# Earlier first products of the up projection, and a chosen allocation order for the down-projection pool

A Trainium2 kernel in Tile, reviewed for correctness before it was run.

## The reference

~~~python
import jax, jax.numpy as jnp
from jax import lax
import numpy as np
D_MODEL = 1024
BATCH = 1
SEQ = 1024
DEPTH = 1
GRID_W = 64
CTX_LEN = 256
RET_HEADS = 8
RET_QK_DIM = 64
RET_V_DIM = 128
RET_QK_WIDTH = RET_HEADS * RET_QK_DIM
RET_V_WIDTH = RET_HEADS * RET_V_DIM
CHUNK = 128
ROPE_BASE = 10000.0
FOURIER_GROUPS = 4
FOURIER_GROUP_DIM = 128
FOURIER_WIDTH = FOURIER_GROUPS * FOURIER_GROUP_DIM
Q_OFF = 0
K_OFF = Q_OFF + RET_QK_WIDTH
V_OFF = K_OFF + RET_QK_WIDTH
G_OFF = V_OFF + RET_V_WIDTH
F_OFF = G_OFF + RET_V_WIDTH
IN_COLS = F_OFF + FOURIER_WIDTH
N_BRANCHES = 2
FFN_DIM = 2816
CONV_W = 3
N_MOD = 6
EPS = 1e-6
kernel_name = "hybrid_retention_fourier_convffn_dit_block"
def rms_norm(x, w):
    x32 = x.astype(jnp.float32)
    y = x32 * lax.rsqrt(jnp.mean(x32 * x32, axis=-1, keepdims=True) + EPS)
    return (y * w.astype(jnp.float32)).astype(x.dtype)
def modulate(h, shift, scale):
    return h * (1 + scale) + shift
def split_heads(t, n_heads):
    b, l, w = t.shape
    return t.reshape(b, l, n_heads, w // n_heads).transpose(0, 2, 1, 3)
def rope_2d(t, row, col):
    n_freq = RET_QK_DIM // 4
    inv = ROPE_BASE ** (-jnp.arange(n_freq, dtype=jnp.float32) / n_freq)
    ang = jnp.concatenate([row[:, None] * inv, col[:, None] * inv], axis=-1)
    cos, sin = jnp.cos(ang), jnp.sin(ang)
    half = RET_QK_DIM // 2
    t1, t2 = t[..., :half], t[..., half:]
    return jnp.concatenate([t1 * cos - t2 * sin, t1 * sin + t2 * cos], axis=-1).astype(t.dtype)
def log_gamma(a):
    return -jnp.exp(a.astype(jnp.float32))
def chunk_retention(q, k, v, a, s0):
    b, h, l, dk = q.shape
    dv = v.shape[-1]
    n = l // CHUNK
    lg = log_gamma(a)
    qc = q.reshape(b, h, n, CHUNK, dk)
    kc = k.reshape(b, h, n, CHUNK, dk)
    vc = v.reshape(b, h, n, CHUNK, dv)
    pos = jnp.arange(CHUNK, dtype=jnp.float32)
    diff = pos[:, None] - pos[None, :]
    intra_decay = jnp.where(diff >= 0, jnp.exp(lg[:, None, None] * jnp.maximum(diff, 0.0)), 0.0)
    scores = jnp.einsum('bhncd,bhnsd->bhncs', qc, kc) * intra_decay[None, :, None]
    intra = jnp.einsum('bhncs,bhnse->bhnce', scores, vc)
    k_dec = kc * jnp.exp(lg[:, None] * (CHUNK - 1 - pos))[None, :, None, :, None]
    kv = jnp.einsum('bhnsd,bhnse->nbhde', k_dec, vc)
    chunk_decay = jnp.exp(lg * CHUNK)[None, :, None, None]
    def step(s, kv_n):
        return chunk_decay * s + kv_n, s
    s_final, s_prev = lax.scan(step, s0.astype(jnp.float32), kv)
    q_dec = qc * jnp.exp(lg[:, None] * (pos + 1))[None, :, None, :, None]
    inter = jnp.einsum('bhncd,nbhde->bhnce', q_dec, s_prev)
    return (intra + inter).reshape(b, h, l, dv), s_final
def retention_state(k, v, a):
    l = k.shape[2]
    lg = log_gamma(a)
    w = jnp.exp(lg[:, None] * (l - 1 - jnp.arange(l, dtype=jnp.float32)))
    return jnp.einsum('bhld,bhle,hl->bhde', k, v, w)
def bidir_retention(q, k, v, a_f, a_b, s_f0, s_b0):
    o_f, s_f = chunk_retention(q, k, v, a_f, s_f0)
    o_b, s_b = chunk_retention(jnp.flip(q, 2), jnp.flip(k, 2), jnp.flip(v, 2), a_b, s_b0)
    return o_f + jnp.flip(o_b, 2), s_f, s_b
def ret_readout(o, g, w_o):
    mu = jnp.mean(o, axis=-1, keepdims=True)
    var = jnp.mean(jnp.square(o - mu), axis=-1, keepdims=True)
    o = (o - mu) * lax.rsqrt(var + EPS)
    b, h, l, dv = o.shape
    o = o.transpose(0, 2, 1, 3).reshape(b, l, h * dv).astype(g.dtype)
    return (o * jax.nn.silu(g)) @ w_o
def fourier_mix(f, w_f):
    b, l, _ = f.shape
    fg = f.reshape(b, l, FOURIER_GROUPS, FOURIER_GROUP_DIM).astype(jnp.float32)
    z = jnp.fft.fft2(fg, axes=(1, 3), norm='ortho').real
    return z.reshape(b, l, FOURIER_WIDTH).astype(f.dtype) @ w_f
def merge_branches(h, ret_d, four_d, w_bg, b_bg, w_out):
    gates = jax.nn.sigmoid(h @ w_bg + b_bg)
    g_r, g_f = jnp.split(gates, N_BRANCHES, axis=-1)
    return (g_r * ret_d + g_f * four_d) @ w_out
def depthwise_conv3(u, w, b):
    up = jnp.pad(u, ((0, 0), (1, 1), (0, 0)))
    return up[:, :-2] * w[0] + up[:, 1:-1] * w[1] + up[:, 2:] * w[2] + b
def conv_ffn(h, w_up, conv_w, conv_b, w_down):
    u = depthwise_conv3(h @ w_up, conv_w, conv_b)
    a, val = jnp.split(u, 2, axis=-1)
    return (jax.nn.gelu(a) * val) @ w_down
def split_proj(p):
    return (p[..., Q_OFF:K_OFF], p[..., K_OFF:V_OFF], p[..., V_OFF:G_OFF],
            p[..., G_OFF:F_OFF], p[..., F_OFF:IN_COLS])
def setup_inputs(seed: int = 0) -> dict:
    key = jax.random.key(seed)
    ks = jax.random.split(key, 24)
    def nrm(k, shape, scale):
        return jax.random.normal(k, shape, jnp.float32) * scale
    d = D_MODEL
    base_decay = jnp.log(-jnp.log1p(-(2.0 ** (-5.0 - jnp.arange(RET_HEADS, dtype=jnp.float32)))))
    return {
        "x": nrm(ks[0], (BATCH, SEQ, d), 1.0),
        "c": nrm(ks[1], (BATCH, d), 1.0),
        "ctx": nrm(ks[2], (BATCH, CTX_LEN, d), 1.0),
        "c_ctx": nrm(ks[3], (d,), 1.0),
        "w_mod": nrm(ks[4], (DEPTH, d, N_MOD * d), 0.5 * d ** -0.5),
        "b_mod": nrm(ks[5], (DEPTH, N_MOD * d), 0.01),
        "norm1_w": 1.0 + nrm(ks[6], (DEPTH, d), 0.05),
        "w_in": nrm(ks[7], (DEPTH, d, IN_COLS), d ** -0.5),
        "ret_decay_f": base_decay[None] + nrm(ks[8], (DEPTH, RET_HEADS), 0.1),
        "ret_decay_b": base_decay[None] + nrm(ks[9], (DEPTH, RET_HEADS), 0.1),
        "w_ret_out": nrm(ks[10], (DEPTH, RET_V_WIDTH, d), RET_V_WIDTH ** -0.5),
        "w_four_out": nrm(ks[11], (DEPTH, FOURIER_WIDTH, d), FOURIER_WIDTH ** -0.5),
        "w_branch_gate": nrm(ks[12], (DEPTH, d, N_BRANCHES * d), d ** -0.5),
        "b_branch_gate": nrm(ks[13], (DEPTH, N_BRANCHES * d), 0.01),
        "w_out": nrm(ks[14], (DEPTH, d, d), d ** -0.5),
        "norm2_w": 1.0 + nrm(ks[15], (DEPTH, d), 0.05),
        "w_up": nrm(ks[16], (DEPTH, d, 2 * FFN_DIM), d ** -0.5),
        "conv_w": nrm(ks[17], (DEPTH, CONV_W, 2 * FFN_DIM), CONV_W ** -0.5),
        "conv_b": nrm(ks[18], (DEPTH, 2 * FFN_DIM), 0.01),
        "w_down": nrm(ks[19], (DEPTH, FFN_DIM, d), FFN_DIM ** -0.5),
        "final_norm_w": 1.0 + nrm(ks[20], (d,), 0.05),
    }
def reference(x, c, ctx, c_ctx, w_mod, b_mod, norm1_w, w_in, ret_decay_f, ret_decay_b,
              w_ret_out, w_four_out, w_branch_gate, b_branch_gate, w_out, norm2_w,
              w_up, conv_w, conv_b, w_down, final_norm_w):
    b, l, _ = x.shape
    rows = l // GRID_W
    row = jnp.repeat(jnp.arange(rows, dtype=jnp.float32), GRID_W)
    col = jnp.tile(jnp.arange(GRID_W, dtype=jnp.float32), rows)
    q_scale = RET_QK_DIM ** -0.5
    silu_c = jax.nn.silu(c)
    silu_cc = jax.nn.silu(c_ctx)
    xc = ctx
    for layer in range(DEPTH):
        last = layer == DEPTH - 1
        wi = w_in[layer]
        a_f, a_b = ret_decay_f[layer], ret_decay_b[layer]
        mod = silu_c @ w_mod[layer] + b_mod[layer]
        sh1, sc1, g1, sh2, sc2, g2 = [m[:, None, :] for m in jnp.split(mod, N_MOD, axis=-1)]
        mc = jnp.split(silu_cc @ w_mod[layer] + b_mod[layer], N_MOD)
        h = modulate(rms_norm(x, norm1_w[layer]), sh1, sc1)
        hc = modulate(rms_norm(xc, norm1_w[layer]), mc[0], mc[1])
        if last:
            kc = split_heads(hc @ wi[:, K_OFF:V_OFF], RET_HEADS)
            vc = split_heads(hc @ wi[:, V_OFF:G_OFF], RET_HEADS)
            s_f = retention_state(kc, vc, a_f)
            s_b = retention_state(jnp.flip(kc, 2), jnp.flip(vc, 2), a_b)
        else:
            qc, kc, vc, gc, fc = split_proj(hc @ wi)
            qc = split_heads(qc, RET_HEADS) * q_scale
            kc = split_heads(kc, RET_HEADS)
            vc = split_heads(vc, RET_HEADS)
            zeros = jnp.zeros((b, RET_HEADS, RET_QK_DIM, RET_V_DIM), jnp.float32)
            oc, s_f, s_b = bidir_retention(qc, kc, vc, a_f, a_b, zeros, zeros)
            yc = merge_branches(hc, ret_readout(oc, gc, w_ret_out[layer]),
                                fourier_mix(fc, w_four_out[layer]),
                                w_branch_gate[layer], b_branch_gate[layer], w_out[layer])
            xc = xc + mc[2] * yc
            hc2 = modulate(rms_norm(xc, norm2_w[layer]), mc[3], mc[4])
            xc = xc + mc[5] * conv_ffn(hc2, w_up[layer], conv_w[layer], conv_b[layer], w_down[layer])
        q, k, v, g, f = split_proj(h @ wi)
        q = rope_2d(split_heads(q, RET_HEADS), row, col) * q_scale
        k = rope_2d(split_heads(k, RET_HEADS), row, col)
        v = split_heads(v, RET_HEADS)
        o, _, _ = bidir_retention(q, k, v, a_f, a_b, s_f, s_b)
        y = merge_branches(h, ret_readout(o, g, w_ret_out[layer]),
                           fourier_mix(f, w_four_out[layer]),
                           w_branch_gate[layer], b_branch_gate[layer], w_out[layer])
        x = x + g1 * y
        h2 = modulate(rms_norm(x, norm2_w[layer]), sh2, sc2)
        x = x + g2 * conv_ffn(h2, w_up[layer], conv_w[layer], conv_b[layer], w_down[layer])
    return rms_norm(x, final_norm_w)
_drawn_inputs = setup_inputs
def setup_inputs(seed=0):
    import zlib
    import numpy as np
    out = dict(_drawn_inputs(seed))
    spreads = {}
    factors = {'b_mod': 4.894, 'norm1_w': 4.289, 'b_branch_gate': 33.104, 'norm2_w': 3.36, 'conv_b': 8.0}
    for name, (base, spread) in spreads.items():
        noise = np.random.default_rng([zlib.crc32(name.encode()), seed]).standard_normal(out[name].shape)
        drawn = base * np.exp(spread * noise) if base else spread * noise
        out[name] = __import__('jax').numpy.asarray(drawn.astype(out[name].dtype))
    for name, factor in factors.items():
        out[name] = (out[name] * factor).astype(out[name].dtype)
    return out
~~~

## The kernel before

This version passed the check below.

Parts that the change does not touch are left out, as marked.

~~~python
from contextlib import ExitStack
import concourse.bass as bass
import concourse.tile as tile
from concourse import mybir
from concourse.masks import make_identity
from concourse._compat import with_exitstack
F32 = mybir.dt.float32
F32R = mybir.dt.float32r
I32 = mybir.dt.int32
AF = mybir.ActivationFunctionType
ALU = mybir.AluOpType
PSUM = bass.MemoryType.PSUM
DRAM = bass.MemoryType.DRAM
P = 128
D = 1024
L = 1024
LC = 256
KD = D // P
NT = L // P
H = 8
QK = 64
FF = 2816
NF = FF // P
NH = NF // 2
EPS = 1e-6
GRID_W = 64
T4 = 17
ONACT = (1,1,0,0)
MODS = (2, 2, 2, 2)
ONPOOL = (3,5)
SPLIT_U = ((1, 0),)
LOG2E = 1.4426950408889634
MAGIC = 12582912.0
LN2_HI = -0.693359375
LN2_LO = 2.12194440e-4
EXP_C = [1.0, 0.5, 1.0 / 6, 1.0 / 24, 1.0 / 120, 1.0 / 720, 1.0 / 5040]
@with_exitstack
def tile_block(ctx: ExitStack, tc: tile.TileContext, a: dict, out: bass.AP):
    nc = tc.nc
    V, S, T, G = nc.vector, nc.scalar, nc.tensor, nc.gpsimd
    dma = nc.sync.dma_start
    def tt(out, in0, in1, op):
        V.tensor_tensor(out=out, in0=in0, in1=in1, op=op)
    def tsc(out, in0, s1, op0, s2=None, op1=None):
        if op1 is None:
            V.tensor_scalar(out=out, in0=in0, scalar1=s1, scalar2=None, op0=op0)
        else:
            V.tensor_scalar(out=out, in0=in0, scalar1=s1, scalar2=s2, op0=op0, op1=op1)
    def stt(out, in0, s, in1, op0, op1):
        V.scalar_tensor_tensor(out=out, in0=in0, scalar=s, in1=in1, op0=op0, op1=op1)
    ADD, SUB, MUL = ALU.add, ALU.subtract, ALU.mult
    const = ctx.enter_context(tc.tile_pool(name="const", bufs=1))
    wps = ctx.enter_context(ExitStack())
    wp = wps.enter_context(tc.tile_pool(name="wp", bufs=2, side="right"))
    ops = ctx.enter_context(ExitStack())
    ap = ops.enter_context(tc.tile_pool(name="ap", bufs=4))
    dr = ctx.enter_context(tc.tile_pool(name="dr", bufs=1, space=DRAM))
    ident = const.tile([P, P], F32, name="ident")
    make_identity(nc, ident)
    silrow = const.tile([P, D], F32, name="silrow")
    modc = const.tile([P, 4, KD], F32, name="modc")
    sel = const.tile([P, 2], F32, name="sel")
    bmodc = const.tile([P, 6, KD], F32, name="bmodc")
    norms = const.tile([P, 2, KD], F32, name="norms")
    a1 = const.tile([P, KD, 2], F32, name="a1")
    b1 = const.tile([P, KD, 2], F32, name="b1")
    a2 = const.tile([P, KD], F32, name="a2")
    b2 = modc[:, 2, :]
    bbg = const.tile([P, 16], F32, name="bbg")
    convw = const.tile([P, 2 * NF, 3], F32, name="convw")
    convb = const.tile([P, 2 * NF], F32, name="convb")
    mhalf = const.tile([P, 4], F32, name="mhalf")
    epsc = const.tile([P, 1], F32, name="epsc")
    ycx = silrow[:, :LC]
    ones = const.tile([P, 256], F32, name="ones")
    V.memset(mhalf, -0.5)
    V.memset(epsc, EPS)
    r_d = dr.tile([H, P, L], F32, name="r_d")
    sr_d = dr.tile([KD, P, L], F32, name="sr_d")
    t_d = dr.tile([KD, P, L], F32, name="t_d")
    g_d = [dr.tile([1, L], F32, name=f"g_d{i}") for i in range(2)]
# ... lines 82 to 84 left out
    def wload(w, i, name, scale=None, pool=None):
        hi, lo = ((pool or wp).tile([P, 2048], F32R, tag=f"w{n}", name=f"{name}{i}{n}") for n in ("hi", "lo"))
        for s in range(2):
            raw = wp.tile([P, 1024], F32, tag="wraw", bufs=3, name=f"{name}{i}r{s}")
            dma(raw, w[i, s])
            if scale is not None:
                tt(raw, raw, scale, MUL)
            c = slice(s * 1024, s * 1024 + 1024)
            split(hi[:, c], lo[:, c], raw)
        return hi, lo
    def wload_k(w, i, name, k=KD, scale=None, pool=None):
        return view(wload(w, i, name, scale, pool), "p (k n) -> p k n", k=k)
    def mm3(o, l, r, first, last):
# ... lines 98 to 104 left out
    ALL = slice(None)
# ... lines 106 to 108 left out
    pr = [pst.enter_context(tc.tile_pool(name="pr0", bufs=2, space=PSUM))]
    kps = ctx.enter_context(ExitStack())
    kp = kps.enter_context(tc.tile_pool(name="kp", bufs=1, space=PSUM))
    rcount = [0]
    def mmt(name):
        return pm[0].tile([P, 1024], F32, tag="mm", name=name)
    halves = []
    def half():
        if not halves:
            for i in (0, 1):
                ps = rt(f"half{i}")
                halves.extend((ps[:, :256], ps[:, 256:]))
        halves.append(halves.pop(0))
        return halves[-1]
    pm = []
    def rt(name):
        rcount[0] += 1
        return pr[rcount[0] % len(pr)].tile([P, 512], F32, tag="r", name=name)
    def mod_cols(pool, sil, w, j):
        ps = half()
        for s in range(2):
            raw = pool.tile([P, 1024], F32, tag="mraw", bufs=8, name=f"m1_{j}r{s}")
            dma(raw, w[j, s])
            for q in range(4):
                T.matmul(ps[32 * q:32 * q + 32, :], sil[:, 4 * s + q, :], raw[:, blk(q, 256)],
                         start=(s == 0), stop=(s == 1), tile_position=(0, 32 * q))
        rows = pool.tile([P, 256], F32, tag="mrows", bufs=2, name=f"m1_{j}rows")
# ... lines 136 to 142 left out
    def mod_dot(i):
        raw = wp.tile([P, 1024], F32, tag="wraw", bufs=3, name=f"mt{i}")
        dma(raw, a["wmT"][i])
        q, j = divmod(i, KD)
        acc = const.tile([P, 2], F32, tag="modh", bufs=2, name=f"mh{i}")
        for h in range(2):
            c = blk(h, 512)
            V.scalar_tensor_tensor(out=raw[:, c], in0=raw[:, c], scalar=1.0, in1=silrow[:, c], op0=MUL, op1=MUL,
                                   accum_out=acc[:, h:h + 1])
        stt(modc[:, q, j:j + 1], acc[:, 0:1], acc[:, 1:2], bmodc[:, 2 + q, j:j + 1], ADD, ADD)
        if j == KD - 1:
            if q == 1:
                stt(a2, modc[:, 1, :], 1.0, norms[:, 1, :], ADD, MUL)
            elif q != 2:
                ps = rt(f"gt{q}")
                T.transpose(out=ps[0:KD, 0:P], in_=modc[:, q, :], identity=ident)
                row = const.tile([KD, P], F32, tag="grow", name=f"gr{q}")
                S.copy(row, ps[0:KD, 0:P])
                dma(g_d[q // 3].rearrange("a (k p) -> (a k) p", p=P), row)
    def t2(pool, name, n=512, dt=F32, tag="t2"):
        return pool.tile([P, 512], dt, tag=tag, bufs=T2[tag], name=name)[:, :n]
# ... lines 164 to 176 left out
    def rstd_bc(pool, slices, n, name, y=None):
# ... lines 178 to 186 left out
        if y is None:
            y = pool.tile([P, n], F32, name=f"y{name}")
# ... lines 189 to 206 left out
    hT = [tuple(ap.tile([P, KD, 512], F32R, tag="A", name=f"h{t}{n}") for n in "hl") for t in range(2)]
    T2 = {"t2": 5}
    with tc.tile_pool(name="sp", bufs=1) as sp:
        xh = [sp.tile([P, KD, 512], F32, name=f"xh{t}") for t in range(2)]
        ccs = sp.tile([P, KD, 2], F32, name="ccs")
        sil = sp.tile([P, KD, 32], F32, name="sil")
# ... lines 213 to 216 left out
        V.memset(ones[:, 128:256], 1.0 / 32)
        w0 = [None] * KD
        groups = [(g // 2, blk(g % 2, 256), (2 * g, 2 * g + 1)) for g in range(4)]
        def load_x(g):
# ... lines 221 to 226 left out
        w0t = [tuple(wp.tile([P, 4, 512], F32R, tag=f"w{n}", name=f"w0{i}{n}") for n in ("hi", "lo")) for i in range(2)]
        def load_w0(q):
            raw = wp.tile([P, 1024], F32, tag="wraw", bufs=3, name=f"w0r{q}")
            dma(raw, a["w_qkv0"][q // 2, q % 2])
            raw = raw.rearrange("p (k n) -> p k n", k=2)
            for k in range(2):
                w0[2 * q + k] = pick(w0t[q // 2], ALL, 2 * (q % 2) + k)
            ks = slice(2 * (q % 2), 2 * (q % 2) + 2)
            split(w0t[q // 2][0][:, ks], w0t[q // 2][1][:, ks], raw)
        def k_step(k, n, ps):
            mm3(ps, pick(hT[n // 4], ALL, k, blk(n % 4)), w0[k], k == 0, k == KD - 1)
# ... lines 238 to 251 left out
        psk = [kp.tile([P, 512], F32, name=f"pk{n}") for n in range(6)]
# ... lines 253 to 277 left out
        for k in range(1, KD):
# ... lines 279 to 287 left out
            if k == 4:
                cs = [sp.tile([P, 4, 256], F32, tag="mraw", bufs=8, name=f"cs{i}") for i in range(2)]
# ... lines 290 to 305 left out
    with tc.tile_pool(name="rp", bufs=1) as rp:
        def t4(name, shape=(4, 256), dt=F32):
            return rp.tile([P, *shape], dt, tag="t4", bufs=T4, name=name)
# ... lines 309 to 311 left out
        s0_all = rp.tile([P, H, P], F32, name="s0_all")
        dec = rp.tile([P, 32], F32, name="dec")
        lg = rp.tile([P, 32], F32, name="lg")
        expc = rp.tile([P, 6], F32, name="expc")
        ropec = rp.tile([P, NT, 2, 32], F32, name="ropec")
        decm = rp.tile([P, 4, P], F32, name="decm")
        sm = rp.tile([P, 56], F32, name="sm")
        smx = rp.tile([P, 56], F32, name="smx")
# ... lines 320 to 323 left out
        def decay_tables(p):
            x = t2(rp, f"dx{p}", tag="t2b")
            tab = rp.tile([P, 4, P], F32, tag="tab", bufs=1, name=f"tab{p}")
# ... lines 327 to 374 left out
        def retention(p, qkr, vt, tab, sg):
# ... lines 376 to 412 left out
            for t in range(2):
# ... lines 414 to 418 left out
                for i in range(2):
# ... lines 420 to 428 left out
                    st = rp.tile([P, 4, 6], F32, tag="st", bufs=2, name=f"st{h}{t}")
                    mv = rp.tile([P, 4, 2], F32, tag="mv", bufs=2, name=f"mv{h}{t}")
                    rs = rp.tile([P, 4], F32, tag="rst", bufs=2, name=f"rst{h}{t}")
                    nm = rp.tile([P, 4], F32, tag="nm", bufs=2, name=f"nm{h}{t}")
# ... lines 433 to 469 left out
        pm.append(pst.enter_context(tc.tile_pool(name="pm", bufs=2, space=PSUM)))
        pr.append(pst.enter_context(tc.tile_pool(name="pr1", bufs=2, space=PSUM)))
# ... lines 472 to 494 left out
        def run_mods(n):
            for _ in range(min(n, len(mods))):
                mod_dot(mods.pop(0))
        retention(0, qkr, vt, tab, sg)
        for p in range(1, 4):
# ... lines 500 to 533 left out
    with tc.tile_pool(name="zp", bufs=1) as zp, tc.tile_pool(name="fp", bufs=1) as fp:
        z = tuple(zp.tile([P, 4, L], F32R, name=f"z{n}") for n in "hl")
        fourc = zp.tile([P, 1664], F32, name="fourc")
        cdft = zp.tile([P, 129], F32, name="cdft")
        x64 = zp.tile([P, 5, 4], F32, name="x64")
        dma(fourc, a["fourc"])
        dma(cdft, a["cdft"])
        def spectra(g, ps, X):
            f = fp.tile([P, L], F32, tag="f", name=f"f{g}")
            S.copy(f, ps)
            eo = fp.tile([P, L], F32, tag="eo", name=f"eo{g}")
            F = fp.tile([P, L], F32, tag="F", name=f"F{g}")
# ... lines 546 to 561 left out
            C, SN = cdft[:, 0:65], cdft[:, 65:129]
# ... lines 563 to 577 left out
        OC, OS, DC, DS, DD, EC, ES = 0, 512, 1024, 1152, 1280, 1408, 1536
# ... lines 579 to 582 left out
        def transform(pr_, X):
# ... lines 584 to 593 left out
            q = fp.tile([P, 512], F32, tag="q", bufs=1, name=f"q{pr_}")
            S.copy(q, pn)
            zf = fp.tile([P, L + 1], F32, tag="zf", bufs=1, name=f"zf{pr_}")
# ... lines 597 to 604 left out
        def nyquist():
# ... lines 606 to 612 left out
            zn = tuple(fp.tile([P, L], F32R, tag=t, name=f"zn{t}")[0:4] for t in ("eo", "F"))
# ... lines 614 to 623 left out
        for i in range(2):
            w = wload_k(a["w_f"], i, "wf")
            X = fp.tile([P, 9, P], F32, tag="X", name=f"X{i}")
# ... lines 627 to 635 left out
        place(zn)
        wfo = None
        for i in range(4):
            w = wload_k(a["w_bg"], 4 + i, "wbf")
            if i % 2 == 0:
                wfo = wload_k(a["w_four"], i // 2, "wfo", 4, pool=zp)
            ss = [fp.tile([P, L], F32, tag="s", bufs=2, name=f"s{2 * i + j}") for j in range(2)]
# ... lines 643 to 654 left out
                dma(t_d[m], ss[j])
                run_mods(MODS[3])
    pst.close()
    pr[:] = [ctx.enter_context(tc.tile_pool(name="px", bufs=8, space=PSUM, reuse_waits="tile"))]
    x2_d = [dr.tile([P, L], F32, name=f"x2_d{n}") for n in range(NT)]
    h_d = [dr.tile([P, L], F32, name=f"h_d{n}") for n in range(4)]
    p_d = [[dr.tile([P, 512], F32, name=f"p_d{q}_{j}") for j in range(NH)] for q in range(7)]
    bp = ops.enter_context(tc.tile_pool(name="bp", bufs=3, reuse_waits="tile"))
    def big(pool, name):
        return pool.tile([P, KD, 512], F32R, tag="A" if pool is ap else "B", name=name)
    def pair(pool, name):
        return pool.tile([P, 2, 4, 512], F32R, tag="A" if pool is ap else "B", name=name)
    def load_r(t):
        r = tuple(big(ap, f"r{t}{n}") for n in "hl")
        for q in range(4):
            raw = wp.tile([P, 1024], F32, tag="wraw", bufs=3, name=f"rraw{t}{q}")
            raw = raw.rearrange("p (h n) -> p h n", h=2)
            hs = slice(2 * q, 2 * q + 2)
            dma(raw, r_d[hs, :, blk(t, 512)].rearrange("h p n -> p h n"))
            split(r[0][:, hs, :], r[1][:, hs, :], raw)
        return r
    def sum_sq(junk, src, ss, i):
        S.activation(junk, src, AF.Square, accum_out=ss[:, i:i + 1])
    def rms_rstd(ss):
        tt(ss[:, 0:1], ss[:, 0:1], ss[:, 1:2], ADD)
        tsc(ss[:, 0:1], ss[:, 0:1], 1.0 / D, MUL, EPS, ADD)
        G.tensor_tensor(out=ss[:, 0:1], in0=ss[:, 0:1], in1=mhalf[:, 0:1], op=ALU.pow)
        return ss[:, 0:1]
    def ssq(name):
        return const.tile([P, 2], F32, tag="ssq", bufs=8, name=f"ssq{name}")
    hops = {}
    order = [j + NH * e for j in range(NH) for e in range(2)]
    wops = {}
    bank = {}
    def chain(ps, x, y, first):
        for k in range(4):
            for l, r in ((0, 0), (0, 1), (1, 0)):
                T.matmul(ps, x[:, l, k], y[:, r, k], start=(first and k == 0 and l + r == 0),
                         stop=(k == 3 and l == 1), skip_group_check=True)
    def wop(i, name, src):
        t = fw.tile([P, 2, 4, P], F32R, tag="op", bufs=8, name=f"w{name}{i}")
        split(t[:, 0], t[:, 1], src)
        wops[i, name] = t
    def up_load(i, s):
        raw = fw.tile([P, 2, 4, P], F32, tag="raw", bufs=3, name=f"u{i}r{s}")
        dma(raw.rearrange("p a k n -> p (a k n)"), a["w_up"][i, s])
        wops[i, s] = raw
    def up_prep0(i):
        up_load(i, 0)
        wop(i, "b11", wops[i, 0][:, 0])
        wop(i, "b21", wops[i, 0][:, 1])
    def up_first(i):
        bank[i, "x"], bank[i, "z"] = rt(f"x{i}"), rt(f"z{i}")
        chain(bank[i, "x"], wops[i, "b11"], hops["a11"], True)
        chain(bank[i, "z"], wops[i, "b21"], hops["a12"], True)
    with tc.tile_pool(name="mp", bufs=2, reuse_waits="tile") as mp:
        g1 = mp.tile([P, L], F32, tag="g1", bufs=1, name="g1")
        dma(g1, g_d[0].partition_broadcast(P))
        def xn(name, shape=(2, 512)):
            return mp.tile([P, *shape], F32, tag="xn", bufs=6, name=name)
        def wo_mm(ps, y, w, q, n):
            for k in range(4):
                mm3(ps, pick(y, ALL, 4 * q + k, blk(n)), pick(w, ALL, k), k + q == 0, k + q == 4)
        def wo_out(ps, d, i, ss):
            tt(ps, ps, g1[:, blk(i, 512)], MUL)
            tt(d, d, ps, ADD)
            sum_sq(ps, d, ss, i)
        xrs = {}
        def norm(t, n, acc, ss):
            dma(x2_d[4 * t + n], acc)
            xrs[t, n] = xn(f"xr{t}{n}", (L,))
            S.mul(xrs[t, n], acc, rms_rstd(ss))
        def hops_out(t, n):
            xr = xrs.pop((t, n))
            hv = xn(f"hv{t}{n}", (KD, P))
            for h in range(2):
                ps = rt(f"tr{t}{n}{h}")
                for k in range(4):
                    T.transpose(out=ps[:, blk(k)], in_=xr[:, blk(4 * h + k)], identity=ident)
                for k in range(4):
                    m, b = (v[:, 4 * h + k:4 * h + k + 1] for v in (a2, b2))
                    if k % 2:
                        tsc(hv[:, 4 * h + k], ps[:, blk(k)], m, MUL, b, ADD)
                    else:
                        S.activation(hv[:, 4 * h + k], ps[:, blk(k)], AF.Identity, bias=b, scale=m)
            def hop(name, src):
                split(hops[name][:, 0, :, blk(n)], hops[name][:, 1, :, blk(n)], src)
            lo, hi = hv[:, 0:4], hv[:, 4:8]
            if t == 0:
                dma(h_d[n].rearrange("p (k c) -> p k c", k=KD), hv)
                hop("a11", lo)
                hop("a12", hi)
            else:
                h1, s12 = xn(f"h1{n}", (KD, P)), xn(f"s12{n}", (2, 4, P))
                dma(h1, h_d[n].rearrange("p (k c) -> p k c", k=KD))
                s1, s2, s3, s4 = s12[:, 0], s12[:, 1], h1[:, 0:4], h1[:, 4:8]
                tt(s3, s3, lo, SUB)
                tt(s2, hi, s3, SUB)
                hop("s2", s2)
                tt(s1, lo, hi, ADD)
                hop("s1", s1)
                hop("s3", s3)
                tt(s4, s4, s2, SUB)
                hop("s4", s4)
                hop("a22", hi)
        r = load_r(0)
        for t in range(2):
            y = tuple(big(ap if t == 0 else bp, f"y{t}{n}") for n in "hl")
            for i in range(4):
                w = wload_k(a["w_ret"], i, f"wr{t}")
                sr, tf = xn(f"sr{t}{i}"), xn(f"tf{t}{i}")
                ms = slice(2 * i, 2 * i + 2)
                dma(sr, sr_d[ms, :, blk(t, 512)].rearrange("m p n -> p m n"))
                dma(tf, t_d[ms, :, blk(t, 512)].rearrange("m p n -> p m n"))
                for j in range(2):
                    ps = rt(f"re{t}{i}{j}")
                    for k in range(KD):
                        mm3(ps, pick(w, ALL, k, blk(j)), pick(r, ALL, k), k == 0, k == KD - 1)
                    tt(sr[:, j], sr[:, j], ps, MUL)
                    tt(sr[:, j], sr[:, j], tf[:, j], ADD)
                    split(y[0][:, 2 * i + j, :], y[1][:, 2 * i + j, :], sr[:, j])
                    if t == 1 and i < 2:
                        hops_out(0, 2 * i + j)
            acc = [mp.tile([P, L], F32, tag="acc", bufs=4, name=f"acc{4 * t + n}") for n in range(4)]
            for n in range(4):
                dma(acc[n], a["xn"][4 * t + n])
            sqs = [ssq(f"b{t}{n}") for n in range(4)]
            pns = [rt(f"wo{t}0{n}") for n in range(4)]
            for q in range(2):
                w = wload_k(a["w_out"], q, f"wo{t}", 4)
                for n in range(4):
                    wo_mm(pns[n], y, w, q, n)
            for n in range(4):
                wo_out(pns[n], acc[n][:, 0:512], 0, sqs[n])
            ws = [wload_k(a["w_out"], 2 + q, f"wo{t}", 4) for q in range(2)]
            if t == 0:
                r = load_r(1)
                hops["a11"], hops["a12"] = pair(ap, "a11"), pair(ap, "a12")
            else:
                wps.close()
                fw = ops.enter_context(tc.tile_pool(name="fw", bufs=1, side="right", reuse_waits="tile"))
                for n, pool in (("s2", bp), ("s1", ap), ("s3", ap), ("s4", bp), ("a22", bp)):
                    hops[n] = pair(pool, n)
            for n in range(4):
                ps = rt(f"wo{t}1{n}")
                for q in range(2):
                    wo_mm(ps, y, ws[q], q, n)
                wo_out(ps, acc[n][:, 512:], 1, sqs[n])
                norm(t, n, acc[n], sqs[n])
                if t == 1:
                    if n > 1:
                        up_prep0(order[n - 2])
                    if n > 0:
                        hops_out(t, n - 1)
        for i in order[:2]:
            up_first(i)
        hops_out(1, 3)
    with tc.tile_pool(name="ff", bufs=1, reuse_waits="tile") as ff:
        def t5(i, n):
            return ff.tile([P, 4, P], F32, tag="T", bufs=4, name=f"{n}_{i}")
        def up_prep(i):
            up_load(i, 1)
            (b11, b21), (b12, b22) = ((wops[i, s][:, 0], wops[i, s][:, 1]) for s in range(2))
            t1, t2_, t3, t4_ = (t5(i, f"t{q}") for q in range(1, 5))
            tt(t1, b12, b11, SUB)
            tt(t2_, b22, t1, SUB)
            wop(i, "t2", t2_)
            wop(i, "t1", t1)
            tt(t3, b22, b12, SUB)
            wop(i, "t3", t3)
            wop(i, "b22", b22)
            tt(t4_, b21, t2_, SUB)
            wop(i, "t4", t4_)
        def up_mm(i):
            x, z, y = bank[i, "x"], bank[i, "z"], rt(f"y{i}")
            ca, cv = (ff.tile([P, L], F32, tag="c", bufs=4, name=f"c{n}{i}") for n in "av")
            lo, hi = slice(0, 512), slice(512, 1024)
            S.copy(ca[:, lo], x)
            tt(ca[:, lo], ca[:, lo], z, ADD)
            chain(x, wops[i, "t2"], hops["s2"], False)
            S.copy(cv[:, lo], x)
            chain(y, wops[i, "t1"], hops["s1"], True)
            S.copy(cv[:, hi], y)
            chain(x, wops[i, "t3"], hops["s3"], False)
            tt(cv[:, hi], cv[:, hi], x, ADD)
            chain(y, wops[i, "b22"], hops["s4"], False)
            tt(cv[:, lo], cv[:, lo], y, ADD)
            chain(x, wops[i, "t4"], hops["a22"], False)
            S.copy(ca[:, hi], x)
            return ca, cv
        def conv(i, ca, cv):
            u = []
            for j, c in ((0, ca), (1, cv)):
                ch = i + NF * j
                tl = ff.tile([P, L], F32, tag="t", bufs=4, name=f"t{i}{j}")
                S.activation(tl, c, AF.Identity, bias=convb[:, ch:ch + 1], scale=convw[:, ch, 1:2])
                stt(tl[:, 1:], c[:, :-1], convw[:, ch, 0:1], tl[:, 1:], MUL, ADD)
                stt(tl[:, :-1], c[:, 1:], convw[:, ch, 2:3], tl[:, :-1], MUL, ADD)
                u.append(tl)
            S.activation(u[0], u[0], AF.Gelu_apprx_tanh)
            tt(u[0], u[0], u[1], MUL)
            return u[0]
        def sums(j, pa, pb):
            A11, A21, A12, A22 = pa[:, 0:512], pa[:, 512:], pb[:, 0:512], pb[:, 512:]
            G.dma_start(p_d[0][j], A11)
            G.dma_start(p_d[1][j], A12)
            G.dma_start(p_d[6][j], A22)
            s1, s2, s3 = (ff.tile([P, 512], F32, tag="s", bufs=2, name=f"s{q}_{j}") for q in range(1, 4))
            tt(s1, A21, A22, ADD)
            G.dma_start(p_d[3][j], s1)
            tt(s2, s1, A11, SUB)
            G.dma_start(p_d[2][j], s2)
            tt(s3, A11, A21, SUB)
            G.dma_start(p_d[4][j], s3)
            tt(A12, A12, s2, SUB)
            G.dma_start(p_d[5][j], A12)
        def down_first(k):
            raw = fw.tile([P, 2, 512], F32, tag="raw", bufs=3, name=f"d0raw{k}")
            dma(raw[:, 0], p_d[0][k])
            dma(raw[:, 1], a["w_down"][0, k])
            if k % 2 == 0:
                first.append(ap.tile([P, 2, 4, 512], F32R, tag="A", name=f"first{k}"))
            op = first[k // 2][:, k % 2]
            split(op[:, 0:2], op[:, 2:4], raw)
        first = []
        up_prep(order[0])
        for n, i in enumerate(order):
            cs = up_mm(i)
            if n + 1 < NF:
                if n > 0:
                    up_prep0(order[n + 1])
                    up_first(order[n + 1])
                up_prep(order[n + 1])
            else:
                for k in range(4):
                    down_first(k)
            p = conv(i, *cs)
            if n % 2 == 0:
                pa = p
            else:
                sums(n // 2, pa, p)
    ops.close()
    with tc.tile_pool(name="dp", bufs=1, reuse_waits="tile") as dp:
        def dop(tag, name, src):
            t = dp.tile([P, 2, 512], F32R, tag=tag, bufs=3, name=name)
            split(t[:, 0], t[:, 1], src)
            return t[:, 0], t[:, 1]
        def a_op(q, k):
            raw = dp.tile([P, 512], F32, tag="pr", bufs=6, name=f"pr{q}{k}")
            dma(raw, p_d[q][k])
            return dop("oa", f"oa{q}{k}", raw)
        def step(ps, x, y, first, ns):
            for n in ns:
                for l, r in ((0, 0), (0, 1), (1, 0)):
                    T.matmul(ps[n], x[l][:, blk(n)], y[r], start=(first and l + r == 0), stop=(l == 1),
                             skip_group_check=True)
        raws = {}
        def draw(n, k):
            raws[n, k] = dp.tile([P, 512], F32, tag=f"raw{n}_{k}", name=f"d{n}_{k}")
            dma(raws[n, k], a["w_down"][n, k])
        N4, K = range(4), range(NH)
        X = [rt(f"dx{n}") for n in N4]
        for k in K:
            if k < 4:
                op = first[k // 2][:, k % 2]
                step(X, (op[:, 0], op[:, 2]), (op[:, 1], op[:, 3]), k == 0, N4)
            else:
                ra = a_op(0, k)
                draw(0, k)
                step(X, ra, dop("ob", f"ob0{k}", raws[0, k]), False, N4)
        c = [[dp.tile([P, 512], F32, name=f"c{q}{n}") for n in N4] for q in range(3)]
        Y = [rt(f"dy{n}") for n in N4]
        for k in K:
            if k < 4:
                draw(0, k)
            draw(2, k)
            tt(raws[0, k], raws[2, k], raws[0, k], SUB)
            step(Y, a_op(3, k), dop("ob", f"ob3{k}", raws[0, k]), k == 0, N4)
            if k < 4:
                S.copy(c[0][k], X[k])
        for k in K:
            draw(3, k)
            tt(raws[0, k], raws[3, k], raws[0, k], SUB)
            step(X, a_op(2, k), dop("ob", f"ob2{k}", raws[0, k]), False, N4)
            if k < 4:
                S.copy(c[2][k], Y[k])
        for k in K:
            step(Y, a_op(5, k), dop("ob", f"ob5{k}", raws[3, k]), False, N4)
            tt(raws[2, k], raws[3, k], raws[2, k], SUB)
            if k < 4:
                S.copy(c[1][k], X[k])
        g2 = dp.tile([P, L], F32, name="g2")
        fnw = dp.tile([P, L], F32, name="fnw")
        dma(g2, g_d[1].partition_broadcast(P))
        dma(fnw, a["fnw"].partition_broadcast(P))
        for k in K:
            step(X, a_op(4, k), dop("ob", f"ob4{k}", raws[2, k]), False, N4)
            draw(1, k)
            tt(raws[0, k], raws[1, k], raws[0, k], SUB)
            if k < 4:
                tt(c[1][k], c[1][k], Y[k], ADD)
        x2s, ots, sss = {}, {}, {}
        def fin(n, q, h):
            if n not in x2s:
                x2s[n] = dp.tile([P, L], F32, tag="x2", bufs=4, name=f"x2_{n}")
                dma(x2s[n], x2_d[n])
                ots[n] = dp.tile([P, L], F32, tag="ot", bufs=4, name=f"ot{n}")
                sss[n] = ssq(f"f{n}")
            cs = blk(q, 512)
            tt(ots[n][:, cs], h, g2[:, cs], MUL)
            tt(x2s[n][:, cs], x2s[n][:, cs], ots[n][:, cs], ADD)
            sum_sq(ots[n][:, cs], x2s[n][:, cs], sss[n], q)
        def final(n):
            rs = rms_rstd(sss[n])
            for q in range(2):
                cs = blk(q, 512)
                stt(ots[n][:, cs], x2s[n][:, cs], rs, fnw[:, cs], MUL, MUL)
                dma(out[blk(n), cs], ots[n][:, cs])
        Z = [rt(f"dz{n}") for n in N4]
        for k in K:
            step(Z, a_op(1, k), dop("ob", f"ob1{k}", raws[1, k]), k == 0, N4)
            if k < 4:
                tt(c[2][k], c[2][k], X[k], ADD)
            elif k < 8:
                fin(k - 4, 1, c[1][k - 4])
        last = []
        for k in K:
            o = a_op(6, k), dop("ob", f"ob6{k}", raws[0, k])
            if k < NH - 3:
                step(X, *o, False, N4)
            else:
                last.append(o)
            if k < 4:
                tt(c[0][k], c[0][k], Z[k], ADD)
                fin(k, 0, c[0][k])
                final(k)
            elif k < 8:
                fin(k, 1, c[2][k - 4])
        for n in N4:
            for o in last:
                step(X, *o, False, (n,))
            fin(4 + n, 0, X[n])
            final(4 + n)
def _layouts(x, c, ctx, c_ctx, w_mod, b_mod, norm1_w, w_in, ret_decay_f, ret_decay_b, w_ret_out, w_four_out,
             w_branch_gate, b_branch_gate, w_out, norm2_w, w_up, conv_w, conv_b, w_down, final_norm_w):
    import numpy as np
    f32 = np.float32
    C = np.ascontiguousarray
    def cols(w, idx):
        kt = w.shape[0] // P
        s = w[:, idx].reshape(kt, P, len(idx)).transpose(1, 0, 2).reshape(P, 2, -1)
        return s.transpose(1, 0, 2)
    def chunks(w, groups):
        return C(np.stack([cols(w, g) for g in groups]))
    def rng(a, n):
        return np.arange(a, a + n)
    o = {}
    xs, cx = x[0], ctx[0]
    o["xT"] = C(xs.T.reshape(2, 4, P, 4, 256).transpose(3, 0, 2, 1, 4).reshape(8, P, 1024))
    o["xn"] = C(xs.reshape(NT, P, D))
    o["ctxT"] = C(cx.T.reshape(KD, P, LC).transpose(1, 0, 2))
    o["cc"] = C(np.stack([c[0], c_ctx], -1).reshape(KD, P, 2).transpose(1, 0, 2))
    wm, bm = w_mod[0], b_mod[0]
    pair = lambda i0, i1: [np.concatenate([rng(i0 * D + P * j, P), rng(i1 * D + P * j, P)]) for j in range(KD)]
    o["wm1"] = chunks(wm, pair(1, 0))
    o["wmT"] = C(wm.reshape(D, 6, KD, P)[:, [2, 4, 3, 5]].transpose(1, 2, 3, 0).reshape(4 * KD, P, D))
    o["crow"] = C(c[0:1])
    bs = bm.reshape(6, KD, P)
    o["bmodc"] = C(bs[[1, 0, 2, 4, 3, 5]].transpose(2, 0, 1))
    o["norms"] = C(np.stack([norm1_w[0], norm2_w[0]]).reshape(2, KD, P).transpose(2, 0, 1))
    o["fnw"] = C(final_norm_w[None])
    wi = w_in[0]
    ko, vo, go, fo = 512, 1024, 2048, 3072
    qk = [np.concatenate([rng(P * p, P), rng(ko + P * p, P)]) for p in range(4)]
    qkv0 = np.concatenate([qk[0], rng(vo, 256)])
    o["w_qkv0"] = C(np.stack([cols(wi[512 * i:512 * i + 512], qkv0) for i in range(2)]))
    o["w_qk"] = chunks(wi, qk[1:])
    o["w_v"] = chunks(wi, [rng(vo + 256 * p, 256) for p in range(4)])
    o["w_g"] = chunks(wi, [rng(go + 256 * p, 256) for p in range(4)])
    o["w_f"] = chunks(wi, [rng(fo + 256 * i, 256) for i in range(2)])
    o["w_kc"] = chunks(wi, [rng(ko + 256 * i, 256) for i in range(2)])
    o["w_bg"] = chunks(w_branch_gate[0], [rng(256 * i, 256) for i in range(8)])
    o["bbg"] = C(b_branch_gate[0].reshape(16, P).T)
    o["w_ret"] = chunks(w_ret_out[0], [rng(256 * i, 256) for i in range(4)])
    fr = np.arange(64)
    back = np.where(fr, 128 - fr, 64)
    four_rows = np.concatenate([P * (2 * q + g) + f for q in range(2) for f in (fr, back) for g in range(2)])
    o["w_four"] = chunks(w_four_out[0][four_rows], [rng(512 * i, 512) for i in range(2)])
    o["w_out"] = C(np.stack([cols(w_out[0][512 * q:512 * q + 512], rng(512 * i, 512)) for i in range(2) for q in range(2)]))
    o["w_up"] = C(w_up[0].reshape(2, 4, P, 2, NF, P).transpose(4, 3, 2, 0, 1, 5).reshape(NF, 2, P, 1024))
    o["w_down"] = C(w_down[0].reshape(2, NH, P, 2, 512).transpose(3, 0, 1, 2, 4).reshape(4, NH, P, 512))
    o["convw"] = C(conv_w[0].T.reshape(2 * NF, P, 3).transpose(1, 0, 2))
    o["convb"] = C(conv_b[0].reshape(2 * NF, P).T)
    df, db = ret_decay_f[0], ret_decay_b[0]
    dec = np.empty((P, 32), f32)
    dec[:, 0:8], dec[:, 8:16] = df, db
    dec[:64, 16:24], dec[64:, 16:24] = df, db
    for h in range(H):
        r = slice(64 * (h % 2), 64 * (h % 2) + 64)
        dec[r, 24 + 2 * (h // 2)], dec[r, 25 + 2 * (h // 2)] = df[h], db[h]
    o["dec"] = dec
    s = np.arange(P)
    l = np.arange(LC).reshape(2, P)
    o["expc"] = C(np.stack([127 - s, s, 255 - l[0], l[0], 255 - l[1], l[1]], -1).astype(f32))
    d = s[None, :] - s[:, None]
    one = np.ones((P, 1))
    o["decm"] = C(np.stack([np.maximum(d, 0), np.maximum(-d, 0), one * (s + 1), one * (128 - s)], 1).astype(f32))
    t = np.arange(L)
    inv = (f32(10000.0) ** (-np.arange(16, dtype=f32) / f32(16))).astype(f32)
    ang = np.concatenate([(t // GRID_W).astype(f32)[:, None] * inv, (t % GRID_W).astype(f32)[:, None] * inv], 1)
    cs = np.stack([np.cos(ang), np.sin(ang)], 1).astype(f32)
    o["ropec"] = C(cs.reshape(NT, P, 2, 32).transpose(1, 0, 2, 3))
    def dft(ll, kk, n, fn):
        return fn(2 * np.pi * ((ll[:, None] * kk[None, :]) % n) / n)
    sc = 1.0 / np.sqrt(1024.0 * 128.0)
    r = np.arange
    odd = lambda n: 2 * r(n) + 1
    oc, on = dft(r(256), odd(256), 1024, np.cos), dft(r(256) + 1, odd(256), 1024, np.sin)
    dd = np.zeros((P, P))
    dd[64:, :64], dd[:64, 64:] = dft(r(64) + 1, odd(64), 256, np.sin), dft(r(64), odd(64), 256, np.cos)
    four = [oc[:128], oc[128:], on[:128], on[128:], dft(s, odd(128), 512, np.cos), dft(s + 1, odd(128), 512, np.sin),
# ... lines 1076 to 1083 left out
def kernel(**inputs):
# ... lines 1085 to 1089 left out
    aps = {n: nc.dram_tensor(n, v.shape, mybir.dt.from_np(v.dtype), kind="ExternalInput").ap()
           for n, v in arrays.items()}
    out = nc.dram_tensor("out", (L, D), F32, kind="ExternalOutput").ap()
# ... lines 1093 to 1097 left out
~~~

## The change

The change prepares the first operands of three up-projection columns, instead of two, while the second half of the output projection is still running. Their first products can then keep the tensor engine busy before the last normalised tile is transposed. The third column's first weight half is loaded again later, so that its staging slot is free in the meantime. In the final phase the pool's tiles are declared up front in a chosen order, so that tiles needed early lie over memory freed early and late ones lie over operands still in use.

~~~diff
--- before.py
+++ after.py
@@ -801,19 +801,21 @@
                     wo_mm(ps, y, ws[q], q, n)
                 wo_out(ps, acc[n][:, 512:], 1, sqs[n])
                 norm(t, n, acc[n], sqs[n])
                 if t == 1:
-                    if n > 1:
-                        up_prep0(order[n - 2])
+                    if n > 0:
+                        up_prep0(order[n - 1])
                     if n > 0:
                         hops_out(t, n - 1)
-        for i in order[:2]:
+        for i in order[:3]:
             up_first(i)
         hops_out(1, 3)
     with tc.tile_pool(name="ff", bufs=1, reuse_waits="tile") as ff:
         def t5(i, n):
             return ff.tile([P, 4, P], F32, tag="T", bufs=4, name=f"{n}_{i}")
         def up_prep(i):
+            if i == order[2]:
+                up_load(i, 0)
             up_load(i, 1)
             (b11, b21), (b12, b22) = ((wops[i, s][:, 0], wops[i, s][:, 1]) for s in range(2))
             t1, t2_, t3, t4_ = (t5(i, f"t{q}") for q in range(1, 5))
             tt(t1, b12, b11, SUB)
@@ -880,9 +882,9 @@
         up_prep(order[0])
         for n, i in enumerate(order):
             cs = up_mm(i)
             if n + 1 < NF:
-                if n > 0:
+                if n > 1:
                     up_prep0(order[n + 1])
                     up_first(order[n + 1])
                 up_prep(order[n + 1])
             else:
@@ -895,25 +897,36 @@
                 sums(n // 2, pa, p)
     ops.close()
     with tc.tile_pool(name="dp", bufs=1, reuse_waits="tile") as dp:
         def dop(tag, name, src):
-            t = dp.tile([P, 2, 512], F32R, tag=tag, bufs=3, name=name)
+            t = early.pop(tag, None) or dp.tile([P, 2, 512], F32R, tag=tag, bufs=3, name=name)
             split(t[:, 0], t[:, 1], src)
             return t[:, 0], t[:, 1]
         def a_op(q, k):
-            raw = dp.tile([P, 512], F32, tag="pr", bufs=6, name=f"pr{q}{k}")
+            raw = early.pop("pr", None) or dp.tile([P, 512], F32, tag="pr", bufs=6, name=f"pr{q}{k}")
             dma(raw, p_d[q][k])
             return dop("oa", f"oa{q}{k}", raw)
         def step(ps, x, y, first, ns):
             for n in ns:
                 for l, r in ((0, 0), (0, 1), (1, 0)):
                     T.matmul(ps[n], x[l][:, blk(n)], y[r], start=(first and l + r == 0), stop=(l == 1),
                              skip_group_check=True)
-        raws = {}
+        N4, K = range(4), range(NH)
+        raws, early = {}, {}
+        def alloc(*nk):
+            for n, k in nk:
+                raws[n, k] = dp.tile([P, 512], F32, name=f"d{n}_{k}")
         def draw(n, k):
-            raws[n, k] = dp.tile([P, 512], F32, tag=f"raw{n}_{k}", name=f"d{n}_{k}")
             dma(raws[n, k], a["w_down"][n, k])
-        N4, K = range(4), range(NH)
+        early["oa"] = dp.tile([P, 2, 512], F32R, tag="oa", bufs=3, name="oa04")
+        alloc((0, 4), (0, 5))
+        c = [[dp.tile([P, 512], F32, name=f"c{q}{n}") for n in N4] for q in range(3)]
+        alloc(*((3, k) for k in range(4)))
+        early["ob"] = dp.tile([P, 2, 512], F32R, tag="ob", bufs=3, name="ob04")
+        alloc((0, 6), (0, 7))
+        early["pr"] = dp.tile([P, 512], F32, tag="pr", bufs=6, name="pr04")
+        alloc(*((0, k) for k in (8, 9, 10, 0, 1, 2, 3)))
+        alloc(*((2, k) for k in K), *((3, k) for k in K if k > 3), *((1, k) for k in K))
         X = [rt(f"dx{n}") for n in N4]
         for k in K:
             if k < 4:
                 op = first[k // 2][:, k % 2]
@@ -921,9 +934,8 @@
             else:
                 ra = a_op(0, k)
                 draw(0, k)
                 step(X, ra, dop("ob", f"ob0{k}", raws[0, k]), False, N4)
-        c = [[dp.tile([P, 512], F32, name=f"c{q}{n}") for n in N4] for q in range(3)]
         Y = [rt(f"dy{n}") for n in N4]
         for k in K:
             if k < 4:
                 draw(0, k)
~~~

## The check

The check is the build for the chip, then a run in the instruction-level simulator with its race detector on. The run must end, and the outputs must be finite and agree with the reference within bounds. The ways it can end:

A. it passes
B. a data race: two accesses to the same memory (SBUF, PSUM or DRAM) that nothing orders, a PSUM bank conflict among them
C. a semaphore race: a wait that different increments can meet, or an increment or clear that is not ordered with a wait and can change what the wait sees
D. deadlock or hang: instructions wait on each other for ever, whether the build finds the cycle, the simulator stops, or the run times out
E. NaN or inf turns up in an output or on the way
F. wrong values: finite, but they differ from the reference by more than the check allows
G. a read of memory that was never written or still holds another tile's data, or an access out of bounds
H. the build refuses the kernel: no space, an operand or instruction that the hardware rules do not allow, or a check of the builder such as low-precision accumulation
I. the chip stops the program with an error

## The review, before the run

**Staging slots (`raw`, `bufs=3`), the place to trust least.** The code now writes these tiles in the order R00, R10, R20 (columns `order[0..2]`, half 0), R01, R11, R20', R21, R30, and so on.
- R00 and R10 stay live until their `up_prep`, which reads `b11` and `b21`. When `up_prep(order[0])` calls `up_load(i, 1)`, all three slots have been handed out.
- R20's only readers are the two `wop` splits in `up_prep0(order[2])`, because `if i == order[2]: up_load(i, 0)` replaces `wops[i, 0]` before `up_prep` reads it. R20 is therefore released without R01, and R01 takes its slot.
- A strict ring would give R01 the slot of R00. R00 is released only after `tt(t1, b12, b11, SUB)`, which needs R01, so that would deadlock. Tile allocates from a free pool at first write, so the free slot is found.
- Afterwards R00 and R01 go free and R11 takes one of them. R20' has the remaining free slot, and R21 waits only for column 1's `up_prep`. From R30 on the old steady pattern holds.

**Operand slots (`op`, `bufs=8`).** Six tiles are written before `up_prep(order[0])`, which adds five. The ninth needs a released slot, such as that of `b11` of column 0, released by `up_first(order[0])`. Apart from its own operands and two banks, that needs only `a11` and `a12`, complete after `hops_out(0, 3)`. There is no cycle.

**PSUM (`px`, 8 banks).** Three `up_first` calls hold x and z for three columns, six banks. `hops_out(1, 3)` takes two more, exactly eight. `y` of column 0 is the ninth and gets a bank once a transpose has been evacuated or z has been added. The transposes do not depend on `up_mm`. Each open accumulation has its own bank, so no `start` clears another group's bits.

**Trip counts.** `up_first` runs for `order[0..2]`, then for `order[n + 1]` with n = 2..20, which gives 3..21. `up_prep` covers 0, then 1..21. Each column gets each call once. `order[2]` is 1, and the reload brings the same bytes, so the arithmetic is unchanged.

**Memory under `fw`.** `wps.close()` comes while `ws` is still to be read by `wo_mm`. Now two `up_prep0` calls, instead of one, are traced before the n = 3 products. `ws` holds all four hi/lo slots, 32 KiB of the 44 KiB beneath `fw`. The earlier version already put one raw and two op tiles there before those reads, and they cannot all fit the 12 KiB `wraw` region. Release after all accessors, late ones included, was therefore already exercised. `wo_mm` does not depend on `up_prep0`, so waiting cannot close a cycle.

**Memory under `dp`.** `first` is read after `ops.close()`, as before. The new `dp.tile` calls precede those reads, but a slot is given at first write, and every `dp` write is still traced after the k < 4 `step(X, ...)` calls. Those matmuls need no `dp` tile. A poor guess about which `ap` slots hold `first` costs time only.

**Coverage and space in `dp`.** `alloc` names (0,4..10), (0,0..3), all of row 2, row 3 as 0..3 plus 4..10, and all of row 1. That is 44 tiles, each drawn once before use. Untagged tiles take their name as tag, as `c` already did. The sum is still about 188 KiB: 36 for oa/ob/pr, 88 for raws, 24 for `c`, 8 for g2/fnw, 32 for x2/ot.

**Early handles.** `early.pop(...) or dp.tile(...)` relies on a tile being truthy. Shapes, dtypes and tags match, and each early tile is the first written of its tag. The repeated name `u1r0` should be harmless, since loop tiles commonly share a name.

**Numerics and DRAM.** The order of products and sums is unchanged, and the `p_d`, `x2_d` and `w_down` traffic is the same.

Chances: A 0.87, B 0.02, C 0.005, D 0.05, E 0.005, F 0.01, G 0.015, H 0.02, I 0.005.

Forecast: A

## The result

The version passed the check. It also gave the right result on a Trainium2 chip.

## An earlier try

An earlier version of this change deadlocked:

~~~text
DeadlockException: Deadlock detected!
Tile u0r1_7803 (needed by I-7804, InstDMACopy from kernel.py::700) is waiting for a slot of tag 'raw' of pool 'fw' (bufs=3); all of that tag's slots are held by u0r0_7485, u11r0_7563, u1r0_7641.
If the tiles on a line above must be live at the same time, raise bufs= for their tag or give some of them another tag.
  line 1103, in kernel: with tile.TileContext(nc, schedule_with_timeline_sim=True) as tc:
~~~

From that version to this one:

~~~diff
--- before.py
+++ after.py
@@ -807,18 +807,20 @@
                     if n > 0:
                         hops_out(t, n - 1)
         for i in order[:3]:
             up_first(i)
         hops_out(1, 3)
     with tc.tile_pool(name="ff", bufs=1, reuse_waits="tile") as ff:
         def t5(i, n):
             return ff.tile([P, 4, P], F32, tag="T", bufs=4, name=f"{n}_{i}")
         def up_prep(i):
+            if i == order[2]:
+                up_load(i, 0)
             up_load(i, 1)
             (b11, b21), (b12, b22) = ((wops[i, s][:, 0], wops[i, s][:, 1]) for s in range(2))
             t1, t2_, t3, t4_ = (t5(i, f"t{q}") for q in range(1, 5))
             tt(t1, b12, b11, SUB)
             tt(t2_, b22, t1, SUB)
             wop(i, "t2", t2_)
             wop(i, "t1", t1)
             tt(t3, b22, b12, SUB)
             wop(i, "t3", t3)
~~~

## Which parts matter

Each of these was run through the same check:

- the change without its part at lines 899 to 899 (from `t = dp.tile([P, 2, 512], F32R, tag=tag, bufs=3, name=name)`) of the kernel before: passed the check
- the change without its part at lines 903 to 903 (from `raw = dp.tile([P, 512], F32, tag="pr", bufs=6, name=f"pr{q}{k}")`) of the kernel before: passed the check

## Why

**The `raw` ring decides it, and the earlier try shows how.** `order` interleaves j and j + 11, so `order[0..2]` is 0, 11, 1. In code order, `up_prep0` on the trips n = 1, 2, 3 writes u0r0, u11r0 and u1r0, which fills `bufs=3`. Only then does `up_prep(order[0])` write u0r1.

In the earlier try each of the three holders still had a reader after that write. u0r0 is read by `tt(t1, b12, b11, SUB)`, which also reads u0r1. u11r0 and u1r0 waited for their own `up_prep`, whose second halves come after u0r1 in the tag's order. The waiter u0r1 therefore stood before every release it needed, and the build reported exactly those three holders.

The only difference in the passing version is `if i == order[2]:` with `up_load(i, 0)`. It rebinds `wops[i, 0]` before `up_prep` unpacks it. The first u1r0 is then read only by the two `wop` splits in `up_prep0`, which precede u0r1. Its slot comes free and u0r1 takes it. Once `up_prep(order[0])` has read u0r0 and u0r1, two slots are free for u11r1 and the reloaded u1r0. u1r1 takes one that `up_prep(order[1])` frees.

**The splits that free that slot are not blocked.** They fill the fifth and sixth of eight `op` slots. Column 0 then writes five more operands. The ninth `op` tile needs a release, and the `up_first` calls give it, since they are the last readers of each `b11` and `b21`. Apart from those operands and two banks per column, they need only `a11` and `a12`, which `hops_out(0, 3)` has completed.

**PSUM.** Three `up_first` calls hold six of eight `px` banks, and the two transposes of `hops_out(1, 3)` fit in the other two. A fourth early column would hold all eight before those transposes and would also need another `raw` slot or a second reload; not run.

**Trip counts.** The loop guard moved to `if n > 1:`, so `up_first` covers `order[0..2]` and then 3 to 21, once each. Leaving `n > 0` would start column `order[2]` twice; not run.

**The final phase.** The `dp.tile` calls now stand before the reads of `first`, whose pool `ops.close()` has released. A tile gets its slot at its first write, and in code order every first write in `dp` still follows the four `step` calls that read `first`. The `alloc` calls name 44 tiles, four rows of eleven, and each is drawn before it is read.

The untagged tiles need one slot each. `c` was already declared that way in the passing kernel, and this pass agrees.

**Parts left out.** With `dop` or `a_op` put back to a plain `dp.tile`, the check still passes. Neither `early.pop`, taken alone, is needed for the check to pass. A tile declared but never written does no harm there.

**Not settled.** No timings are shown, so neither the gain nor the effect of the allocation order is known. Nothing shown fixes which `fw` tile lies over which `wp` tile. Only one of the two `early.pop` lines was removed at a time.

## On a chip

This version also gave the right result on a Trainium2 chip, as the result states. The accumulation groups are covered by the comparison with the reference, not by an error report: the Trainium skill's page "PSUM — Partial Sum Buffer" says that one group's first matmul clearing another's written-bits gives wrong numbers and no error on the chip. By the code each open x, z and y has a bank of its own; what the chip does under other timings is not shown.

## The review in hindsight

The forecast was right, and the deciding step was the reader list: "R20's only readers are the two `wop` splits in `up_prep0(order[2])`". The earlier try confirms it, because it differs only in lacking the reload and stops at the write the review called R01.

One supporting argument was left incomplete. The review said of one raw and two op tiles that "they cannot all fit the 12 KiB `wraw` region". Each is 1024 four-byte values per partition, 4 KiB, so together they are exactly 12 KiB. Size alone does not rule out the fit; the claim may hold, but it needs the placement of tags inside the two pools, which was not worked out. The conclusion stands on the paragraph's last sentence, that `wo_mm` does not depend on `up_prep0`, so waiting for the old weights cannot close a cycle.

## What to carry to other kernels

When preparation is moved earlier by one more item, list every tile of each ring with its last reader, and ask whether some holder can be released without the next write of that tag in code order. If all of that tag's slots are held and every holder's release depends on that write, or on a later write of the tag, the build deadlocks. Loading a tile a second time can cure this without another slot, provided that the later code is rebound to the new tile. Count the PSUM banks and operand slots of the added item in the same way.
